# A change to a kernel

A Trainium2 kernel in raw Bass. Each change is traced through the code before it is run; then its result is given, and at the end why.

## The inputs

From the reference program:

~~~python
D_MODEL = 1024
BATCH = 1
SEQ = 512
DEPTH = 2
HEAD_DIM = 64
N_HEADS = 16
DIL_WINDOWS = (128, 512, 2048)
DIL_RATES = (1, 4, 16)
N_DIL = 3
N_KV_HEADS = 2
CMP_STRIDE = 16
CMP_LEN = 32
CMP_HIDDEN = 128
SEL_BLOCK = 64
N_SELECT = 16
SLIDE_WINDOW = 512
D_FF = 2816
Q_BLOCK = 128
ROPE_THETA = 10000.0
EPS = 1e-6
DEPTH_2 = 1
D_MIX = D_MODEL
D_LRU = D_MIX // 2
D_CONV = D_MIX - D_LRU
LRU_HEADS = 8
LRU_HEAD_DIM = D_LRU // LRU_HEADS
LRU_CONV_WIDTH = 4
LRU_C = 8.0
LRU_A_MIN = 0.9
LRU_A_MAX = 0.999
CONV_GROUPS = 8
CONV_GROUP_DIM = D_CONV // CONV_GROUPS
CONF_KERNEL = 31
PEER_HEADS = 8
PEER_N_KEYS = 128
PEER_N_EXPERTS = PEER_N_KEYS ** 2
PEER_D_QUERY = 256
PEER_HALF = PEER_D_QUERY // 2
PEER_TOPK = 16
PEER_BLOCK = 128
_drawn_inputs = setup_inputs
def setup_inputs(seed=0):
    out = dict(first_inputs(seed))
    for name, value in second_inputs(seed + 1).items():
        if name != "x":
            out[name + "_2"] = value
    return out
def setup_inputs(seed=0):
    import zlib
    import numpy as np
    out = dict(_drawn_inputs(seed))
    spreads = {}
    factors = {'a_q_gain': 6.881,
     'a_k_gain': 7.149,
     'kv_norm_g': 4.644,
     'kv_k_gain': 8.0,
     'b_q_gain': 8.0,
     'lru_b_rg_2': 36.591,
     'lru_b_ig_2': 7.661,
     'conf_norm_g_2': 13.964,
     'conf_norm_b_2': 15.289,
     'beta_lru_2': 17.473,
     'beta_conv_2': 18.682,
     'ffn_norm_g_2': 15.642,
     'final_norm_g_2': 8.694,
     'mix_norm_g_2': 2.744}
    for name, (base, spread) in spreads.items():
        noise = np.random.default_rng([zlib.crc32(name.encode()), seed]).standard_normal(out[name].shape)
        drawn = base * np.exp(spread * noise) if base else spread * noise
        out[name] = __import__('jax').numpy.asarray(drawn.astype(out[name].dtype))
    for name, factor in factors.items():
        out[name] = (out[name] * factor).astype(out[name].dtype)
    return out
~~~

## The kernel

This version passes the check below. Parts that the changes do not touch are left out, as marked.

~~~python
import concourse.bass as bass
import numpy as np
from concourse import mybir
from contextlib import ExitStack
F32 = mybir.dt.float32
F32R = mybir.dt.float32r
BF16 = mybir.dt.bfloat16
U32 = mybir.dt.uint32
ALU = mybir.AluOpType
ACT = mybir.ActivationFunctionType
AX = mybir.AxisListType
P = 128
T = 512
D = 1024
KT = D // P
DFF = 2816
FT = DFF // P
HD = 64
NH = 16
NEG = -1.0e30
EPS = 1e-6
SLAB = 2048
NB = T // P
# ... lines 24 to 39 left out
def scratch(k, ctx, name, shape, dt=F32):
    k.made += 1
    return ctx.enter_context(k.nc.sbuf_tensor(f"{name}_{k.made}", shape, dt))
def signals(k, ctx, prefix, names):
    made = {n: ctx.enter_context(k.nc.semaphore(prefix + n)) for n in names}
    ctx.callback(lambda: [k.nc.gpsimd.sem_clear(sem) for sem in made.values()])
    return made
# ... lines 47 to 93 left out
class Ada:
    def __init__(self, k, ctx, base, ring=ADA_RING):
# ... lines 96 to 116 left out
        k, ve = self.k, self.k.nc.vector
# ... lines 118 to 122 left out
        k, ve = self.k, self.k.nc.vector
# ... lines 124 to 128 left out
    def gains(self, groups):
        k, ve = self.k, self.k.nc.vector
# ... lines 131 to 145 left out
def stage_init(k, d):
    nc = k.nc
    with ExitStack() as ctx:
        par_in, const, ones = signals(k, ctx, "init_", ("par_in", "const", "ones")).values()
        ada = Ada(k, ctx, 0, 2 * KT)
        ring = scratch(k, ctx, "norm_ring", [P, 2, T])
        blk = ctx.enter_context(nc.Block(no_gpsimd_drain=True))
        @blk.sync
        def _(sp):
            sp.dma_start(k.h[:], d["x"]).then_inc(const, 16)
            sp.dma_start(k.cols[:], d["cols"]).then_inc(par_in, 16)
            sp.dma_start(k.ident[:], d["ident"]).then_inc(const, 16)
            sp.wait_ge(const, 32)
            sp.sem_inc(k.n["h"], KT)
            sp.wait_ge(k.init_in[11], 16)
            load_slab(k, sp, 0, 0)
            load_slab(k, sp, 0, 1)
        @blk.gpsimd
        def _(gp):
            ada.load_c(gp, d)
            for m in range(2 * KT):
                ada.load(gp, d, 0, m)
        @blk.scalar
        def _(act):
            ada.silu_c(act)
            for t in range(KT):
                norm_square(k, act, t, t, ring)
            norm_warm(k, act)
            norm_std(k, act)
            split_hi(k, 0, 0)
        @blk.tensor
        def _(pe):
            pe.sem_inc(k.slab_used, 2)
            pe.wait_ge(ones, 1)
            for t in range(KT):
                norm_sum(k, pe, t, ring)
        @blk.vector
        def _(ve):
            ve.sem_inc(k.raw_free, 2)
            ada.credit(ve)
            nc.vector.memset(k.ones[:], 1.0).then_inc(ones, 1)
            ve.wait_ge(ada.s["c"], 1)
            for m in range(2 * KT):
                ada.add(0, m)
                if m == KT:
                    ve.wait_ge(par_in, 16)
                    ada.columns(0, 0)
                if m == 12:
                    norm_rinv(k, ve)
            ada.columns(0, 1)
            ada.gains(2)
            split_lo(k, 0, 0)
# ... lines 198 to 218 left out
        last = k.nc.tensor.matmul(bank(k, SUM_BANK, 1, b), total[:, b * P:(b + 1) * P], k.ones[:, 0:1],
                                  start=b == 0, stop=b == NB - 1)
# ... lines 221 to 224 left out
        last = k.nc.tensor.matmul(bank(k, SUM_BANK, 1, b), ring[:, n % 2, b * P:(b + 1) * P], k.ones[:, 0:1],
                                  start=n == 0 and b == 0, stop=n == KT - 1 and b == NB - 1)
    last.then_inc(k.n["summed"], 1)
def norm_warm(k, act):
    k.nc.scalar.activation(k.r4[:, 2, 0:1], k.ident[:, 0:1], ACT.Sqrt)
# ... lines 230 to 233 left out
    V = k.nc.vector
# ... lines 235 to 241 left out
        last = k.nc.tensor.matmul(bank(k, rb, P, b * P), k.r4[:, 1, b:b + 1].to_broadcast([P, P]), k.ident[:],
                                  start=True, stop=True)
# ... lines 244 to 251 left out
def norm_low(k, ve, stage, gain, shift, rb, permuted=False, between=None):
    V = k.nc.vector
    ve.wait_ge(k.n["r"], k.heads + 1)
    def scaled(t):
        if t > 1:
            ve.wait_ge(k.n["lo"], KT * k.heads + t - 1)
        src, r, dst = k.h[:, t, :], bank(k, rb), stage[:, t % 2, :]
        if permuted:
            src = src.rearrange("p (m r) -> p r m", r=4)
            r = r.rearrange("p (m r) -> p r m", r=4)
            dst = dst.rearrange("p (r m) -> p r m", r=4)
        V.scalar_tensor_tensor(dst, src, gain[:, t:t + 1], r, ALU.mult, ALU.mult).then_inc(k.n["scaled"], 1)
# ... lines 264 to 282 left out
        last = mm(out, k.whi[:, slot, c:c + P], k.xl[:, t, :], start=False, stop=t == KT - 1)
# ... lines 284 to 293 left out
        last = mm(out, k.xl[:, t, r * P:(r + 1) * P], k.whi[:, slot, c:c + n], start=False, stop=t == KT - 1)
    return last
def stage_ffn(k, name, norm, gate, d=None, ada_base=None):
# ... lines 297 to 311 left out
        blk = ctx.enter_context(nc.Block(no_gpsimd_drain=True))
# ... lines 313 to 319 left out
        def _(sp):
            two_step(sp, n_in + n_out, lambda i, c: load_slab(k, sp, i, c), f + 2)
        if ada:
            @blk.gpsimd
            def _(gp):
                ada.load_c(gp, d)
                with gp.Fori(0, 3) as i:
                    for m in range(2 * KT):
                        ada.load(gp, d, i, m)
        @blk.scalar
        def _(act):
            def up(i, c, it):
                act.wait_ge(k.slab_used, 2 * i + f + c + 3)
                act.wait_ge(hid_lo, 2 * i + c + 1)
                nc.scalar.activation(sil[:, c % 2, :], bank(k, c % 2), ACT.Silu).then_inc(silu_ready, 1)
                act.wait_ge(prod_ready, 2 * i + c + 3)
                nc.scalar.activation(hh[:, bass.ds(2 * i + c, 1), :], sil[:, c % 2:c % 2 + 1, :],
                                     ACT.Copy).then_inc(hid_hi, 1)
                split_hi(k, i, f + c + 2)
            norm_high(k, act, sil, norm[1], lambda: split_hi(k, 0, f + 1))
            if ada:
                ada.silu_c(act)
            up_steps(act, up)
            two_step(act, n_out - 1, lambda i, c: split_hi(k, i, c), f + n_in + 2)
            norm_warm(k, act)
            for n, m in enumerate(LAST):
                norm_square(k, act, n, m, sil, total)
            norm_std(k, act)
# ... lines 348 to 433 left out
def bank(k, b, n=T, at=0):
    return k.ps[:, b * T + at:b * T + at + n]
def heads(ap, n=8):
    return ap.rearrange("p (h d) -> p h d", h=n)
def over_heads(ap, n=8):
    return ap.unsqueeze(1).to_broadcast([P, n, ap.shape[1]])
# ... lines 440 to 443 left out
def stage_project_dilated(k, d, hf, norm, qkT, vt, vw, mask):
    nc = k.nc
    f = FIRST["qkv"] + 18 * hf
    with ExitStack() as ctx:
        def sb(name, shape, dt=F32):
            return scratch(k, ctx, name, shape, dt)
# ... lines 450 to 454 left out
        rope, gains = sb("dp_rope", [P, NB, 2, HD]), sb("dp_gains", [P, 6, HD])
        tab = sb("dp_tab", [P, NB, 2, HD])
        s = signals(k, ctx, "dp_", ("const", "proj", "sq", "var", "std", "chain", "freed", "roped", "rot", "tr", "trc", "tab", "kept"))
        blk = ctx.enter_context(nc.Block(no_gpsimd_drain=True))
# ... lines 459 to 464 left out
        def _(sp):
            sp.dma_start(rope[:], d["rope_perm"]).then_inc(s["const"], 16)
            sp.dma_start(gains[:], d["gains"][:, 0:6, :]).then_inc(s["const"], 16)
            if hf == 0:
                sp.dma_start(k.h_dram, k.h[:].rearrange("p k t -> p (k t)")).then_inc(s["kept"], 16)
                sp.dma_start(mask[:], d["mask_dil"]).then_inc(s["kept"], 16)
            two_step(sp, 18, lambda i, c: load_slab(k, sp, i, c), f + 2)
            if hf == 0:
                sp.wait_ge(s["kept"], 32)
        @blk.gpsimd
        def _(gp):
            gp.wait_ge(s["freed"], 16)
            gp.dma_start(k.v_dram.rearrange("r m n -> m r n"), vt[:, 0, :, :]).then_inc(k.v_in, 16)
            gp.wait_ge(k.v_in, 208 * hf + 16)
            for n, (first, _, _) in enumerate(WINDOWS):
                for r in range(NB):
                    gp.dma_start(vw[HD * (r % 2):HD * (r % 2) + HD, n, r // 2, :], k.v_dram[r, first:first + 64, :]).then_inc(k.v_in, 16)
            gp.wait_ge(k.v_in, 208 * hf + 208)
        @blk.tensor
        def _(pe):
            pe.sem_inc(s["tr"], 4)
# ... lines 486 to 525 left out
        def _(act):
            act.sem_inc(s["trc"], 4)
            if hf == 0:
                norm_high(k, act, rot, norm[1])
            with act.Fori(0, 3) as g:
                for c in range(3):
                    split_hi(k, 3 * g, f + 2 * c + 1)
                    if c > 0:
                        for r in range(NB):
                            act.wait_ge(s["tr"], 8 * g + 4 * (c - 1) + r + 5)
                            dst = qkT[:, c - 1, bass.ds(g, 1), :, r * P:(r + 1) * P].rearrange("p a h m -> p (a h) m")
# ... lines 537 to 596 left out
def stage_attend_dilated(k, d, hf, qkT, vt, vw, mask):
    nc = k.nc
    U = 4 * NB
    with ExitStack() as ctx:
        def sb(name, shape, dt=F32):
            return scratch(k, ctx, name, shape, dt)
# ... lines 603 to 606 left out
        kept = k.h[:].rearrange("p k t -> p (k t)").bitcast(F32R).rearrange("p (a k t) -> p a k t", a=2, k=4)
        s = signals(k, ctx, "da_", ("s", "maxed", "neg", "exp", "w", "scaled", "tr", "copied", "pv", "pv0", "high", "o", "back"))
        blk = ctx.enter_context(nc.Block(no_gpsimd_drain=True))
# ... lines 610 to 618 left out
        def _(sp):
            if hf == 1:
                for a, x in ((0, k.xh), (1, k.xl)):
                    sp.dma_start(x[:, 0:4, :].rearrange("p k t -> p (k t)").bitcast(F32),
                                 k.h[:, 4 * a:4 * a + 4, :].rearrange("p k t -> p (k t)")).then_inc(s["back"], 16)
                sp.wait_ge(s["back"], 32)
        @blk.tensor
        def _(pe):
            def scores(u):
# ... lines 628 to 630 left out
                for i in range(4):
                    for h2 in range(2):
                        at = score_bank(u, h2) * T
                        first = max(0, 32 * i - 32)
                        keys = qkT[rows(h2), 1, 0, p, :].rearrange("p (r m) -> p r m", r=NB)[:, :, first:first + 64]
# ... lines 636 to 690 left out
        def _(act):
            A = nc.scalar.activation
            def exps(u, h2):
                act.wait_ge(s["neg"], 2 * u + h2 + 1)
                A(sm[:, u % 3, h2, :], sm[:, u % 3, h2, :], ACT.Exp, scale=HD ** -0.5, bias=ng[:, u % 3, h2:h2 + 1],
                  accum_out=den[:, u % 3, h2:h2 + 1]).then_inc(s["exp"], 1)
            def copies(u, h2):
                p, rq = divmod(u, NB)
                act.wait_ge(s["tr"], 2 * u + h2 + 1)
                if rq == 0 and p:
                    act.wait_ge(s["pv0"], 2 * p - 1 + h2)
                if u > 1:
                    act.wait_ge(s["pv"], 2 * u - 2)
                to = NB + rq % 2
                A(pt[:, h2, rq:to + 1:to - rq, :, :], bank(k, 4 + h2).rearrange("p (a j m) -> p a j m", a=2, j=2), ACT.Copy)\
                    .then_inc(s["copied"], 1)
            def high(p):
                act.wait_ge(s["pv0"], 2 * p + 2)
                A(out_hi(p), bank(k, 6 + p % 2), ACT.Copy).then_inc(s["high"], 1)
            for h2 in range(2):
                exps(0, h2)
            for u in range(U):
                for h2 in range(2):
                    if u + 1 < U:
                        exps(u + 1, h2)
                    if u % NB == 0 and u and h2 == 0:
                        high(u // NB - 1)
                    copies(u, h2)
            high(U // NB - 1)
        @blk.vector
        def _(ve):
# ... lines 722 to 731 left out
                V.tensor_scalar(ng[:, u % 3, h2:h2 + 1], mx[:, u % 3, h2:h2 + 1], -HD ** -0.5, None, ALU.mult).then_inc(s["neg"], 1)
            def scaled(u, h2):
# ... lines 734 to 765 left out
        blk = ctx.enter_context(nc.Block(no_gpsimd_drain=True))
        o = k.h[:].rearrange("p k t -> p (k t)").rearrange("p (r n) -> p r n", r=NB)
        @blk.sync
        def _(sp):
            if attention:
                sp.wait_ge(s["tr"], KT)
            if attention or saved:
                sp.dma_start(k.h[:].rearrange("p k t -> p (k t)"), k.h_dram).then_inc(s["h_back"], 16)
            for c in range(4):
                load_slab(k, sp, 0, f + 2 + c)
# ... lines 776 to 803 left out
        def _(act):
            for kt in range(KT if attention else 0):
                act.wait_ge(s["tr"], kt + 1)
                nc.scalar.activation(k.xh[:, kt, :], bank(k, kt), ACT.Copy).then_inc(s["hi"], 1)
            for kt in range(0 if lru is None else 4):
                act.wait_ge(s["scaled"], kt + 1)
                nc.scalar.activation(k.xh[:, kt, :], lru[:, kt, :], ACT.Copy).then_inc(s["hi"], 1)
            norm_warm(k, act)
            for c in range(4):
                split_hi(k, 0, f + 1 + c)
                for m in range(2 * c - 2, 2 * c) if c else ():
                    norm_square(k, act, m, m, ring, total)
            for m in range(KT - 2, KT):
                norm_square(k, act, m, m, ring, total)
            norm_std(k, act)
# ... lines 819 to 871 left out
def stage_shared_kv(k, d, mod):
    nc = k.nc
    f = FIRST["wkv"]
    NC = 31
    with ExitStack() as ctx:
        def sb(name, shape, dt=F32):
            return scratch(k, ctx, name, shape, dt)
# ... lines 879 to 883 left out
        rope, gains = sb("kv_rope", [P, NB, 2, HD]), sb("kv_gains", [P, 3, HD])
        sq, t, a, b, rot = (sb("kv_" + n, [P, NB, 2, HD]) for n in ("sq", "t", "a", "b", "rot"))
        st = sb("kv_st", [P, 2, 8])
        kT, vn = sb("nsa_kT", [HD, 2, 2, T]), sb("nsa_v", [P, 2, NB, P])
# ... lines 888 to 890 left out
        blk = ctx.enter_context(nc.Block(no_gpsimd_drain=True))
# ... lines 892 to 895 left out
        def _(sp):
            for dst, src in ((w1[:], d["phi_w1"]), (w2[:], d["phi_w2"]), (pos[:], d["cmp_pos"]),
                             (rope[:], d["rope_nat"]), (gains[:], d["gains"][:, 7:10, :])):
                sp.dma_start(dst, src).then_inc(s["const"], 16)
            for c in range(3):
                load_slab(k, sp, 0, f + 2 + c)
            sp.wait_ge(s["freed"], 2)
            sp.dma_start(k.kv_dram["vn"], vn[:]).then_inc(s["kept"], 16)
            sp.wait_ge(s["kt"], 4)
            sp.dma_start(k.kv_dram["kT"], kT[:]).then_inc(s["kept"], 16)
            sp.wait_ge(s["vc"], 1)
            sp.dma_start(k.kv_dram["vc"], vc[:]).then_inc(s["kept"], 16)
            sp.wait_ge(s["kc"], 1)
            sp.dma_start(k.kv_dram["kcT"], kcT[:]).then_inc(s["kept"], 16)
            sp.wait_ge(s["kept"], 64)
# ... lines 911 to 956 left out
        def _(act):
            norm_high(k, act, ct, mod[1], lambda: split_hi(k, 0, f + 1))
            act.wait_ge(k.slab_used, f + 3)
            nc.scalar.activation(ct[:], k.ps[:, 4 * T:6 * T].rearrange("p (i t) -> p i t", i=2),
                                 ACT.Copy).then_inc(s["ct"], 1)
            split_hi(k, 0, f + 2)
            for c in (1, 2):
# ... lines 964 to 968 left out
                if c == 1:
                    act.wait_ge(s["ph1"], 1)
                    for i in range(2):
                        nc.scalar.activation(hid[:, 2 * i:2 * i + 2, :].rearrange("p h c -> p (h c)"),
                                             bank(k, 6, 2 * NC, i * 64), ACT.Silu).then_inc(s["hid"], 1)
                act.wait_ge(s["tr"], c)
# ... lines 975 to 980 left out
            nc.scalar.activation(sq[0:NC, 0], k2, ACT.Square).then_inc(s["sq"], 1)
            act.wait_ge(s["var"], 3)
            nc.scalar.activation(st[0:NC, 0, 0:2], st[0:NC, 0, 0:2], ACT.Sqrt).then_inc(s["std"], 1)
            act.wait_ge(s["trc"], 1)
            nc.scalar.activation(kcT[:], k.ps[0:HD, 6 * T:6 * T + 64].rearrange("p (h c) -> p h c", h=2)[:, :, 0:NC],
                                 ACT.Copy).then_inc(s["kc"], 1)
        @blk.vector
        def _(ve):
            V = nc.vector
            norm_low(k, ve, ct, mod[0], mod[1], SUM_BANK, between=lambda: split_lo(k, 0, f + 1))
            ve.wait_ge(s["const"], 80)
            ve.wait_ge(s["ct"], 1)
            blocks = ct[:].rearrange("p i (c l) -> p i l c", l=16)
            for i in range(2):
                for part in range(2):
                    for odd in range(2):
                        for h in range(2):
                            src = slice(HD * h, HD * h + HD)
# ... lines 999 to 1004 left out
            def norm(c, rows, squares, source, dest, stat, gain):
# ... lines 1006 to 1020 left out
            for c in (1, 2):
                norm(c, P, sq[:].rearrange("p r h d -> p (r h) d"),
                     tok(0, P).rearrange("p r (h d) -> p r h d", h=2), t[:], (st[:, 0, :], st[:, 1, :]),
                     over_heads(gains[:, c, :]))
# ... lines 1025 to 1027 left out
                V.tensor_tensor(a[:], t[:], both(rope[:, :, 0, :]), ALU.mult)
                V.tensor_tensor(b[:, :, :, 0:32], t[:, :, :, 32:64], both(rope[:, :, 1, 0:32]), ALU.mult)
                V.tensor_tensor(b[:, :, :, 32:64], t[:, :, :, 0:32], both(rope[:, :, 1, 32:64]), ALU.mult)\
                    .then_inc(s["mul"], 1)
                ve.wait_ge(s["mul"], c)
                if c == 2:
                    ve.wait_ge(s["tr"], 1)
                V.tensor_tensor(rot[:], a[:], b[:], ALU.add).then_inc(s["rot"], 1)
                if c == 1:
                    split_lo(k, 0, f + 3)
            norm(3, NC, sq[0:NC, 0], k2, t[0:NC, 0], (st[0:NC, 0, 0:2], st[0:NC, 1, 0:2]),
# ... lines 1039 to 1045 stand in the diff
        def sb(name, shape, dt=F32):
# ... lines 1047 to 1069 stand in the diff
            sp.dma_start(blocks[:, :, 0, :], k.kv_dram["vn"].rearrange("p i b (v d) -> p (i b v) d", d=HD)).then_inc(s["kept"], 16)
            for h in range(2):
                sp.dma_start(vcb[32 * h:32 * h + 31, :, HD * h:HD * h + HD], k.kv_dram["vc"]).then_inc(s["kept"], 16)
            for c in range(1, 4):
                load_slab(k, sp, 0, f + 2 + c)
            sp.dma_start(k.h_dram, k.h[:].rearrange("p k t -> p (k t)")).then_inc(s["kept"], 16)
            sp.wait_ge(s["keys_lo"], 1)
# ... lines 1077 to 1094 stand in the diff
                        for pair in range(4):
                            last = nc.tensor.transpose(bank(k, 4 + n % 4, P, pair * P),
                                                       q[:, r, i, pair * P:(pair + 1) * P], k.ident[:])
                        last.then_inc(s["tr"], 1)
            norm_spread(k, pe, SUM_BANK)
            for c in range(2):
                for part in range(2):
                    slab_ready(k, 0, f + 2 * c + part)
                    early = c == 0 and part == 0
                    for j in range(4 if early else 0):
                        last = mm3_tile_moving(k, pe, j, [bank(k, r) for r in range(NB)], f % 2, j * T, T)
# ... lines 1106 to 1111 stand in the diff
                                norm_tile(k, pe, kt)
                            last = mm3_moving(k, bank(k, r), k.xh[:, kt, r * P:(r + 1) * P],
# ... lines 1114 to 1118 left out
                    if part == 1 and c == 0:
                        pe.wait_ge(s["wgl"], 1)
                        out = k.ps[0:48, 4 * T:5 * T]
                        for kt in range(KT):
                            nc.tensor.matmul(out, wgh[:, kt, :], k.xh[:, kt, :], start=kt == 0, stop=False)
                            nc.tensor.matmul(out, wgh[:, kt, :], k.xl[:, kt, :], start=False, stop=False)
                            last = nc.tensor.matmul(out, wgl[:, kt, :], k.xh[:, kt, :], start=False, stop=kt == KT - 1)
                        last.then_inc(s["gates"], 1)
                    if part == 0 and c == 1:
                        pe.wait_ge(s["gT"], 1)
                        for r in range(NB):
                            last = nc.tensor.transpose(bank(k, 5, 48, 64 * r), gT[:, r * P:(r + 1) * P], k.ident[0:48, 0:48])
                        last.then_inc(s["gtr"], 1)
                        pe.wait_ge(s["gcopy"], 1)
                        transposes(0)
# ... lines 1134 to 1177 stand in the diff
                .then_inc(s["tab"], 1)
            for c in range(2):
                if c == 1:
                    split_lo(k, 0, f + 2 * c + 1)
                split_lo(k, 0, f + 2 * c + 2)
# ... lines 1183 to 1189 stand in the diff
                    n = 4 * c + r
                    raw = heads(bank(k, r))
                    ve.wait_ge(s["sq"], n + 1)
                    V.tensor_reduce(ss[:, r, 8 * c:8 * c + 8], heads(sq[:]), AX.X, ALU.add).then_inc(s["red"], 1)
                    if n:
# ... lines 1195 to 1201 stand in the diff
                    V.tensor_tensor(q[:, r, 1, :], a[:], b[:], ALU.add).then_inc(s["q"], 1)
            ve.wait_ge(s["red"], 8)
            V.tensor_scalar(ss[:], ss[:], 1.0 / HD, EPS, ALU.mult, ALU.add).then_inc(s["var"], 1)
            ve.wait_ge(s["std"], 1)
# ... lines 1206 to 1228 stand in the diff
        def head(g):
            return 2 * (g // 4) + g % 2, g % 4 // 2
        def span(b):
            return b * (b + 1) // 2 * P, (b + 1) * P
        def item(g, b):
            return 17 * (g // 4) + 4 * (g % 4) + b + (g % 4 > 2)
        def item_c(p):
            return 17 * p + 12
# ... lines 1237 to 1241 left out
        WIDTH = (T, T, 2 * P)
        def pt_at(g, c, at, n):
# ... lines 1244 to 1270 stand in the diff
                for part in range(2):
                    last = nc.tensor.matmul(bank(k, u % 2, n), qs[:, h % 4, 1, b * P:(b + 1) * P], kk[:, part, at:at + n],
                                            start=part == 0, stop=part == 1)
# ... lines 1274 to 1280 stand in the diff
                    for h2 in range(2):
                        for part in range(2):
                            last = nc.tensor.matmul(bank(k, u % 2, NC, (2 * b + h2) * NC),
                                                    qs[:, (2 * p + h2) % 4, 0, b * P:(b + 1) * P], kc[:, part, at:at + NC],
# ... lines 1285 to 1290 left out
            def turn(g, c):
                if c == 0:
                    pe.wait_ge(s["scaled"], g + 1)
                    pe.wait_ge(s["scaled3"], g + 1)
                to = room(chunk(g, c))
                for kb, at in CHUNKS[c]:
                    for b in range(kb, NB):
                        src = span(b)[0] + kb * P
                        last = nc.tensor.transpose(bank(k, to, P, at + (b - kb) * P), sm[:, g % 4, src:src + P], k.ident[:])
                last.then_inc(s["tr"], 1)
            def turn_c(p):
                pe.wait_ge(s["cscaled"], p + 1)
                to = room(chunk_c(p))
                for b in range(NB):
                    last = nc.tensor.transpose(k.ps[0:2 * NC, to * T + b * P:to * T + (b + 1) * P],
                                               smc[:, p % 2, b, :, :].rearrange("p h n -> p (h n)"), k.ident[:])
                last.then_inc(s["tr"], 1)
# ... lines 1308 to 1321 left out
            def values_c(p):
                pe.wait_ge(s["copied"], chunk_c(p) + 1)
                nc.tensor.matmul(bank(k, 6 + p % 2), vcb[:, p // 4, :], ptc[:, p % 2, :], start=False, stop=False)\
# ... lines 1325 to 1352 left out
                if g % 4 == 2 and ahead:
                    scores_c((g + 4) // 4)
# ... lines 1355 to 1362 stand in the diff
                    act.wait_ge(s["neg"], g + 1)
                A(sm[:, g % 4, at:at + n], sm[:, g % 4, at:at + n], ACT.Exp, scale=rs[:, b, head(g)[0]:head(g)[0] + 1], bias=ng[:, g % 4, b:b + 1],
                  accum_out=den[:, g % 4, b:b + 1]).then_inc(s["exp"], 1)
# ... lines 1366 to 1369 left out
            def scale_last(g):
                at, n = span(3)
                act.wait_ge(s["w"], g + 1)
                A(sm[:, g % 4, at:at + n], sm[:, g % 4, at:at + n], ACT.Copy, scale=w[:, g % 2, 3:4]).then_inc(s["scaled3"], 1)
            def copy(g, c):
                n = chunk(g, c)
                act.wait_ge(s["tr"], n + 1)
                if g > 2:
                    act.wait_ge(s[("pv0", "pv1", "pv2")[c]], (g - 3) // 2 + 1)
                A(pt_at(g, c, 0, WIDTH[c]), bank(k, 2 + n % 4, WIDTH[c]), ACT.Copy).then_inc(s["copied"], 1)
            def copy_c(p):
                n = chunk_c(p)
                act.wait_ge(s["tr"], n + 1)
                if p > 1:
                    act.wait_ge(s["pvc"], p - 1)
                A(ptc[:, p % 2, :], k.ps[0:2 * NC, (2 + n % 4) * T:(3 + n % 4) * T], ACT.Copy).then_inc(s["copied"], 1)
            def out_high(p):
                act.wait_ge(s["pvc"], p + 1)
                act.wait_ge(s["pv2"], 2 * p + 2)
                A(k.xh[:, p, :], bank(k, 6 + p % 2), ACT.Copy).then_inc(s["xh"], 1)
# ... lines 1390 to 1408 left out
        def _(ve):
            V = nc.vector
            def maximum(g, b):
                u = item(g, b)
                at, n = span(b)
                ve.wait_ge(s["s"], u + 1)
                if b == 0 and g > 3:
                    ve.wait_ge(s["tr"], chunk(g - 4, 2) + 1)
                V.tensor_tensor_reduce(out=sm[:, g % 4, at:at + n], in0=bank(k, u % 2, n), in1=causal[:, T - n:T], scale=1.0,
                                       scalar=-3e38, op0=ALU.add, op1=ALU.max, accum_out=mx[:, g % 4, b:b + 1])\
                    .then_inc(s["maxed"], 1)
            def negative(g):
                ve.wait_ge(s["maxed"], item(g, 3) + 1)
                V.scalar_tensor_tensor(ng[:, g % 4, :], mx[:, g % 4, :], -1.0, rs[:, :, head(g)[0]], ALU.mult, ALU.mult)\
                    .then_inc(s["neg"], 1)
            def weights(g):
                h, i = head(g)
                ve.wait_ge(s["exp"], 4 * g + 4)
                if g > 1:
                    ve.wait_ge(s["scaled3"], g - 1)
                V.reciprocal(rd[:, g % 2, :], den[:, g % 4, :]).then_inc(s["rden"], 1)
                ve.wait_ge(s["rden"], g + 1)
                V.tensor_tensor(w[:, g % 2, :], rd[:, g % 2, :], gates[:, :, NH * (1 + i) + h], ALU.mult).then_inc(s["w"], 1)
            def scale(g, b):
# ... lines 1433 to 1435 left out
                last = V.tensor_scalar(sm[:, g % 4, at:at + n], sm[:, g % 4, at:at + n], w[:, g % 2, b:b + 1], None, ALU.mult)
                if b == 2:
# ... lines 1438 to 1444 stand in the diff
                u = item_c(p)
                c = smc[:, p % 2]
                groups = c.rearrange("p b h n -> p (b h) n")
                ve.wait_ge(s["s"], u + 1)
                if p > 1:
                    ve.wait_ge(s["tr"], chunk_c(p - 2) + 1)
                V.tensor_tensor(c, bank(k, u % 2, 2 * NB * NC).rearrange("p (b h n) -> p b h n", b=NB, h=2),
                                mcmp[:].unsqueeze(2).to_broadcast([P, NB, 2, NC]), ALU.add).then_inc(s["maxed"], 1)
                ve.wait_ge(s["maxed"], u + 1)
# ... lines 1454 to 1458 left out
                V.tensor_tensor(groups, groups, flat.unsqueeze(2).to_broadcast([P, 2 * NB, NC]), ALU.subtract)\
                    .then_inc(s["cshift"], 1)
                ve.wait_ge(s["cshift"], p + 1)
                V.tensor_tensor(c, c, rs[:, :, 2 * p:2 * p + 2].unsqueeze(3).to_broadcast([P, NB, 2, NC]), ALU.mult)\
                    .then_inc(s["cneg"], 1)
            def scaled_c(p):
# ... lines 1465 to 1475 left out
                V.tensor_tensor(wc[:], rc[:], gates[:, :, 2 * p:2 * p + 2], ALU.mult).then_inc(s["cw"], 1)
                ve.wait_ge(s["cw"], p + 1)
                V.tensor_tensor(groups, groups, wc[:].rearrange("p b h -> p (b h)").unsqueeze(2)
                                .to_broadcast([P, 2 * NB, NC]), ALU.mult).then_inc(s["cscaled"], 1)
# ... lines 1480 to 1487 stand in the diff
                    weights(g + 2)
                if compressed:
                    if scaling:
                        scale(g + 2, 0)
                        scale(g + 2, 1)
# ... lines 1493 to 1496 left out
                if scaling and not compressed:
                    scale(g + 2, 0)
                    scale(g + 2, 1)
                if ahead:
                    maximum(g + 4, 2)
                if scaling:
                    scale(g + 2, 2)
                if g == -4:
                    staged(1)
                elif g % 2 and (g + 7) // 2 < NH:
                    staged((g + 7) // 2)
# ... lines 1508 to 1515 left out
def stage_nsa(k, d, norm, gate):
    nc = k.nc
    with ExitStack() as ctx:
        qT = scratch(k, ctx, "nsa_qT", [P, 2, 8, T])
        kk = scratch(k, ctx, "nsa_k", [P, 2, 2 * 2 * T], F32R)
        kc = scratch(k, ctx, "nsa_kc", [P, 2, 2 * 32], F32R)
        vz = scratch(k, ctx, "nsa_v", [P, 17 * P])
# ... lines 1523 to 1530 stand in the diff
EARLY = (8, 20, 28)
VE_TAPS = [(tap, t) for tap in range(TAPS) for t in range(3) if t < 2 or tap < TAPS - BY_PE]
# ... lines 1533 to 1537 left out
    V = k.nc.vector
# ... lines 1539 to 1547 left out
    V = k.nc.vector
# ... lines 1549 to 1567 left out
    V = k.nc.vector
# ... lines 1569 to 1576 left out
def stage_mixer_in(k, d, norm, z, glu, acc, diag, xc, ls, consts, mx):
    nc = k.nc
    f = FIRST["win"]
    with ExitStack() as ctx:
        sig = scratch(k, ctx, "mi_sig", [P, 4, T])
        s = signals(k, ctx, "mi_", ("read", "sig", "pad", "glu"))
        blk = ctx.enter_context(nc.Block(no_gpsimd_drain=True))
        @blk.sync
        def _(sp):
            two_step(sp, 8, lambda i, c: load_slab(k, sp, i, c), f + 2)
            for dst, name in consts:
                sp.dma_start(dst[:], d[name]).then_inc(mx["const"], 16)
        @blk.tensor
        def _(pe):
            def step(i, c, first=False):
                slab_ready(k, i, f + c)
                pe.wait_ge(s["read"], 2 * i + c + 1)
                for kt in range(KT if first else 0):
                    last = mm3_tile(k, pe, kt, [bank(k, 2 * (c % 2)), bank(k, 2 * (c % 2) + 1)], (f + c) % 2,
                                    [kt * 256, kt * 256 + P])
                for half in range(0 if first else 2):
                    for kt in range(KT):
                        last = mm3(k, bank(k, 2 * (c % 2) + half), (f + c) % 2, kt * 256 + half * P, k.xh[:, kt, :],
                                   k.xl[:, kt, :], kt == 0, kt == KT - 1)
                last.then_inc(k.slab_used, 1)
            norm_spread(k, pe, SUM_BANK)
            step(0, 0, True)
            step(0, 1)
            two_step(pe, 6, step, 2)
# ... lines 1606 to 1675 left out
def stage_branches(k, z, y, glu, acc, diag, xc, wgt, gones, rows, sel, ls, mx):
    nc = k.nc
    with ExitStack() as ctx:
# ... lines 1679 to 1691 left out
        blk = ctx.enter_context(nc.Block(no_gpsimd_drain=True))
# ... lines 1693 to 1817 left out
        def _(ve):
# ... lines 1819 to 1847 left out
            def scaled(t):
# ... lines 1849 to 1930 left out
def stage_peer(k, d, norm, out):
# ... lines 1932 to 1935 left out
    with ExitStack() as ctx:
        def into(stack):
            return lambda name, shape, dt=F32: scratch(k, stack, name, shape, dt)
        sb = into(ctx)
# ... lines 1940 to 1949 left out
        with ExitStack() as part:
            sb = into(part)
            keys = sb("pr_keys", [P, 16, P])
# ... lines 1953 to 1981 left out
        blk = ctx.enter_context(nc.Block(no_gpsimd_drain=True))
# ... lines 1983 to 2080 left out
        def query(pe, i, c, n):
            slab_ready(k, i, n)
            first = isinstance(i, int)
# ... lines 2084 to 2118 left out
        def values(pe, h, j, first=False, final=False):
# ... lines 2120 to 2189 left out
        def _(act):
# ... lines 2191 to 2219 left out
            def gates_out(i, q):
# ... lines 2221 to 2223 left out
                dst = g[:, q // 8, :, 4 * (q % 8):4 * (q % 8) + 4].rearrange("p i t -> p t i")
# ... lines 2225 to 2536 left out
def constants(np):
# ... lines 2538 to 2541 left out
    rope = np.stack([np.concatenate([c, c], 1), np.concatenate([-s, s], 1)], 1)
# ... lines 2543 to 2552 left out
    return dict(
        rope_perm=rope.reshape(P, 4, 2, HD), rope_nat=rope.reshape(NB, P, 2, HD).transpose(1, 0, 2, 3),
        mask_dil=np.concatenate([band, np.broadcast_to(np.concatenate([rate4, rate16], 1)[:, None], (P, NB, 256))], 2),
        mask_causal=np.concatenate([np.zeros((P, 384)), rate4], 1),
        mask_cmp=np.where((ends[None, None, :] <= t[:, :, None]) & (np.arange(32) < 31), 0.0, NEG),
# ... lines 2558 to 2562 left out
def lru_blocks(np, a):
    w = np.zeros((P, 2, 2, 4, P), np.float32)
    for j, name in enumerate(("lru_w_rg_2", "lru_w_ig_2")):
        src = np.asarray(a[name], np.float32)[0].reshape(2, 4, 2, HD, HD)
# ... lines 2567 to 2569 left out
def more_layouts(np, a):
    f = np.float32
    gains = np.concatenate([a["a_q_gain"][0], a["a_k_gain"][0], a["b_q_gain"], a["kv_k_gain"]], 0).astype(f)
    out = constants(np)
    out.update(
        gains=np.broadcast_to(gains[None], (P, 10, HD)),
        keys=np.asarray(a["peer_sub_keys_2"], f).reshape(16, P, P).transpose(2, 0, 1),
        lru_w=lru_blocks(np, a),
        w_gate=np.asarray(a["b_w_qg"][0][:, 1024:], f).reshape(KT, P, 48).transpose(1, 0, 2),
# ... lines 2579 to 2587 left out
def build(nc, d, out):
# ... lines 2589 to 2591 left out
    with ExitStack() as ctx:
        def sb(name, shape, dt=F32):
            return ctx.enter_context(nc.sbuf_tensor(name, shape, dt))
# ... lines 2595 to 2605 left out
        k.raw = sb("raw", [P, 2, SLAB])
        k.whi = sb("w_hi", [P, 2, SLAB], F32R)
        k.wlo = sb("w_lo", [P, 2, SLAB], F32R)
        k.ps = ctx.enter_context(nc.psum_tensor("ps", [P, 8 * T], F32))
# ... lines 2610 to 2622 left out
        k.kv_dram = {n: nc.dram_tensor(f"{n}_dram", shape, F32).ap() for n, shape in (
# ... lines 2624 to 2707 left out
~~~

## The check

Each version is built for the chip and then run in the instruction-level simulator with its race detector on. The run must end, and the outputs must be finite and agree with the reference within bounds. A version can fail by a data race, a semaphore race, a deadlock, NaN or inf, wrong values, a read of memory that it has not written, or a refusal by the build. The simulator fills memory that was never written with NaN and refuses most reads of bytes that still belong to an earlier tile.

## Change 1, to the kernel above

~~~diff
--- before.py
+++ after.py
@@ -1039,7 +1039,9 @@
                  gains[0:NC, 0, :].unsqueeze(1).to_broadcast([NC, 2, HD]))
             V.tensor_copy(vc[:].rearrange("p h d -> p (h d)"), k.ps[0:NC, 7 * T + P:7 * T + 2 * P]).then_inc(s["vc"], 1)
     k.heads += 1
-def stage_project_nsa(k, d, norm, qT, gates, rs, kk, kc, vz, vcb):
+def own_rows(h):
+    return slice(HD * (h % 2), HD * (h % 2) + HD), slice(HD - HD * (h % 2), P - HD * (h % 2))
+def stage_project_nsa(k, d, norm, qT, gates, rs, kk, kc, vz, vcb, qs, causal, mcmp):
     nc = k.nc
     f = FIRST["wq"]
     with ExitStack() as ctx:
@@ -1047,23 +1049,28 @@
             return scratch(k, ctx, name, shape, dt)
         sq, a, b = (sb("nq_" + n, [P, T]) for n in ("sq", "a", "b"))
         q = sb("nq_q", [P, NB, 2, T])
-        gT = sb("nq_gT", [48, T])
         rope, tab = sb("nq_rope", [P, NB, 2, HD]), sb("nq_tab", [P, NB, 2, HD])
-        wg, wgh, wgl = sb("nq_wg", [P, KT, 48]), sb("nq_wgh", [P, KT, 48], F32R), sb("nq_wgl", [P, KT, 48], F32R)
-        gains = sb("nq_gains", [P, 1, HD])
+        gT = rope[0:48].rearrange("p r a n -> p (r a n)")
+        wgh, wgl = sb("nq_wgh", [P, KT, 48], F32R), sb("nq_wgl", [P, KT, 48], F32R)
+        wg = q[:, 3, 0, 0:KT * 48].rearrange("p (k n) -> p k n", k=KT)
+        gains, gain_row = sb("nq_gains", [P, 1, HD]), sb("nq_gcol", [P, 8])
         ss = sb("nq_ss", [P, NB, NH])
-        kT, kcp = sb("nq_kT", [HD, 2, 2, T]), sb("nq_kcp", [HD, 2, 32])
+        kT, kcp = q[0:HD, 1:3, :, :], sb("nq_kcp", [HD, 2, 32])
         s = signals(k, ctx, "nq_", ("zero", "keys", "keys_hi", "keys_lo", "const", "proj", "sq", "red", "var", "std", "freed", "mul",
-              "q", "tr", "trc", "tab", "wgh", "wgl", "gates", "gT", "gtr", "gcopy", "kept"))
+              "q", "q0", "tr", "trc", "tab", "wgh", "wgl", "gates", "gT", "gtr", "gcopy", "kept", "masks", "qhi0", "qhi"))
         blk = ctx.enter_context(nc.Block(no_gpsimd_drain=True))
         def wait_proj(eng, c, r):
             eng.wait_ge(*((s["proj"], 3 * c + r + 1) if r < 3 else (k.slab_used, f + 2 * c + 4)))
         @blk.sync
         def _(sp):
-            for dst, src in ((rope[:], d["rope_nat"]), (gains[:], d["gains"][:, 6:7, :]), (wg[:], d["w_gate"])):
+            for dst, src in ((rope[:], d["rope_nat"]), (gains[:], d["gains"][:, 6:7, :]), (wg, d["w_gate"])):
                 sp.dma_start(dst, src).then_inc(s["const"], 16)
             load_slab(k, sp, 0, f + 2)
-            sp.dma_start(kT[:], k.kv_dram["kT"]).then_inc(s["keys"], 16)
+            for h in range(2):
+                sp.dma_start(gain_row[HD * h:HD * h + HD, 0:1], d["gains"][0:1, 6, :].rearrange("a d -> d a")).then_inc(s["const"], 16)
+            sp.dma_start(causal[:], d["mask_causal"]).then_inc(s["masks"], 16)
+            sp.dma_start(mcmp[:], d["mask_cmp"]).then_inc(s["masks"], 16)
+            sp.dma_start(kT, k.kv_dram["kT"]).then_inc(s["keys"], 16)
             sp.wait_ge(s["zero"], 4)
             sp.dma_start(kcp[:, :, 0:31], k.kv_dram["kcT"]).then_inc(s["keys"], 16)
             blocks = vz[:, HD:HD + 16 * P].rearrange("p (n a d) -> p n a d", a=2, d=HD)
@@ -1077,18 +1084,26 @@
             sp.dma_start(kk[HD:P].bitcast(F32), kk[0:HD].bitcast(F32)).then_inc(s["kept"], 16)
             sp.dma_start(kc[HD:P].bitcast(F32), kc[0:HD].bitcast(F32)).then_inc(s["kept"], 16)
             sp.wait_ge(s["kept"], 96)
+            sp.wait_ge(s["masks"], 32)
         @blk.gpsimd
         def _(gp):
             nc.gpsimd.memset(kcp[:], 0.0).then_inc(s["zero"], 1)
             nc.gpsimd.memset(vcb[:], 0.0).then_inc(s["zero"], 1)
             nc.gpsimd.memset(vz[:, 0:16 * P].rearrange("p (n a d) -> p n a d", a=2, d=HD)[:, :, 0, :], 0.0).then_inc(s["zero"], 1)
             nc.gpsimd.memset(vz[:, 16 * P:16 * P + HD], 0.0).then_inc(s["zero"], 1)
+            gp.wait_ge(s["trc"], 8)
+            for h in range(1, 4):
+                own, _ = own_rows(h)
+                nc.gpsimd.tensor_copy(qs[own, h, :, :], qT[own, :, h // 2, :]).then_inc(s["qhi"], 1)
+            gp.wait_ge(s["qhi"], 3)
         @blk.tensor
         def _(pe):
             def transposes(c):
                 for r in range(NB):
-                    pe.wait_ge(s["q"], 4 * c + r + 1)
+                    pe.wait_ge(s["q0"], 4 * c + r + 1)
                     for i in range(2):
+                        if i:
+                            pe.wait_ge(s["q"], 4 * c + r + 1)
                         n = 8 * c + 2 * r + i
                         if n >= 4:
                             pe.wait_ge(s["trc"], n - 3)
@@ -1106,6 +1121,7 @@
                     for r in range(NB):
                         if part == 0 and c == 1:
                             pe.wait_ge(s["freed"], r + 1)
+                            pe.wait_ge(s["q0"], r + 1)
                         for j in range(0 if early else 4):
                             kt = 4 * part + j
                             if c == 0 and r == 0:
@@ -1134,44 +1150,55 @@
             transposes(1)
         @blk.scalar
         def _(act):
-            def copies(c):
-                for n in range(8 * c, 8 * c + 8):
-                    r, i = divmod(n - 8 * c, 2)
+            def copies(first, last):
+                for n in range(first, last):
+                    c, (r, i) = n // 8, divmod(n % 8, 2)
                     act.wait_ge(s["tr"], n + 1)
                     nc.scalar.activation(qT[:, i, 4 * c:4 * c + 4, r * P:(r + 1) * P], heads(bank(k, 4 + n % 4), 4),
-                                         ACT.Copy).then_inc(s["trc"], 1)
+                                         ACT.Copy, scale=1.0 if i else gain_row[:, 0:1]).then_inc(s["trc"], 1)
             norm_high(k, act, q[:, 0], norm[1], lambda: split_hi(k, 0, f + 1))
-            act.wait_ge(s["const"], 48)
-            nc.scalar.activation(wgh[:], wg[:], ACT.Copy).then_inc(s["wgh"], 1)
+            act.wait_ge(s["const"], 80)
+            nc.scalar.activation(wgh[:], wg, ACT.Copy).then_inc(s["wgh"], 1)
             for c in range(2):
                 if c == 1:
                     act.wait_ge(s["gates"], 1)
-                    nc.scalar.activation(gT[:], k.ps[0:48, 4 * T:5 * T], ACT.Sigmoid).then_inc(s["gT"], 1)
+                    act.wait_ge(s["tab"], 1)
+                    nc.scalar.activation(gT, k.ps[0:48, 4 * T:5 * T], ACT.Sigmoid).then_inc(s["gT"], 1)
                     split_hi(k, 0, f + 2 * c + 1)
                     act.wait_ge(s["gtr"], 1)
                     nc.scalar.activation(gates[:, :, 0:48], bank(k, 5, 4 * 64).rearrange("p (r n) -> p r n", r=NB)[:, :, 0:48],
                                          ACT.Copy).then_inc(s["gcopy"], 1)
-                    copies(0)
+                    copies(0, 8)
+                    own, _ = own_rows(0)
+                    act.wait_ge(s["trc"], 8)
+                    nc.scalar.activation(qs[own, 0, :, :], qT[own, :, 0, :], ACT.Copy).then_inc(s["qhi0"], 1)
                 split_hi(k, 0, f + 2 * c + 2)
                 if c == 0:
                     act.wait_ge(s["keys"], 32)
                     nc.scalar.activation(kc[0:HD, 0, :], kcp[:].rearrange("p v n -> p (v n)"), ACT.Copy)
-                    nc.scalar.activation(kk[0:HD, 0, :], kT[:].rearrange("p b v t -> p (b v t)"), ACT.Copy).then_inc(s["keys_hi"], 1)
+                    nc.scalar.activation(kk[0:HD, 0, :], kT.rearrange("p b v t -> p (b v t)"), ACT.Copy).then_inc(s["keys_hi"], 1)
                 for r in range(NB):
                     n = 4 * c + r
                     wait_proj(act, c, r)
+                    if c == 1:
+                        act.wait_ge(s["tr"], 2 * r + 1)
+                    elif r == 0:
+                        act.wait_ge(s["keys_lo"], 1)
+                    nc.scalar.activation(q[:, r, 0, :], bank(k, r), ACT.Copy).then_inc(s["q0"], 1)
                     if n:
                         act.wait_ge(s["red"], n)
                     nc.scalar.activation(sq[:], bank(k, r), ACT.Square).then_inc(s["sq"], 1)
+            norm_warm(k, act)
+            copies(8, 14)
             act.wait_ge(s["var"], 1)
             nc.scalar.activation(rs[:], ss[:], ACT.Sqrt).then_inc(s["std"], 1)
-            copies(1)
+            copies(14, 16)
         @blk.vector
         def _(ve):
             V = nc.vector
             norm_low(k, ve, q[:, 0], norm[0], norm[1], SUM_BANK, between=lambda: split_lo(k, 0, f + 1))
             ve.wait_ge(s["wgh"], 1)
-            V.tensor_tensor(wgl[:], wg[:], wgh[:].bitcast(F32), ALU.subtract).then_inc(s["wgl"], 1)
+            V.tensor_tensor(wgl[:], wg, wgh[:].bitcast(F32), ALU.subtract).then_inc(s["wgl"], 1)
             V.tensor_tensor(tab[:, :, 0, :], rope[:, :, 0, :], gains[:].to_broadcast([P, NB, HD]), ALU.mult)
             V.tensor_tensor(tab[:, :, 1, 0:32], rope[:, :, 1, 0:32], gains[:, :, 32:64].to_broadcast([P, NB, 32]), ALU.mult)
             V.tensor_tensor(tab[:, :, 1, 32:64], rope[:, :, 1, 32:64], gains[:, :, 0:32].to_broadcast([P, NB, 32]), ALU.mult)\
@@ -1183,7 +1210,7 @@
                 if c == 0:
                     ve.wait_ge(s["keys_hi"], 1)
                     V.tensor_tensor(kc[0:HD, 1, :], kcp[:].rearrange("p v n -> p (v n)"), kc[0:HD, 0, :].bitcast(F32), ALU.subtract)
-                    V.tensor_tensor(kk[0:HD, 1, :], kT[:].rearrange("p b v t -> p (b v t)"), kk[0:HD, 0, :].bitcast(F32),
+                    V.tensor_tensor(kk[0:HD, 1, :], kT.rearrange("p b v t -> p (b v t)"), kk[0:HD, 0, :].bitcast(F32),
                                     ALU.subtract).then_inc(s["keys_lo"], 1)
                     ve.wait_ge(s["tab"], 1)
                 for r in range(NB):
@@ -1195,7 +1222,6 @@
                         ve.wait_ge(s["q"], n)
                     if c == 1:
                         ve.wait_ge(s["tr"], 2 * r + 2)
-                    V.tensor_tensor(heads(q[:, r, 0, :]), raw, over_heads(gains[:, 0, :]), ALU.mult)
                     rope_mul(V, raw, heads(a[:]), heads(b[:]), tab[:, r, 0, :], tab[:, r, 1, :]).then_inc(s["mul"], 1)
                     ve.wait_ge(s["mul"], n + 1)
                     ve.sem_inc(s["freed"], 1)
@@ -1206,23 +1232,24 @@
             V.reciprocal(ss[:], rs[:]).then_inc(s["var"], 1)
             ve.wait_ge(s["var"], 2)
             V.tensor_scalar(rs[:], ss[:], HD ** -0.5, None, ALU.mult)
+            own, other = own_rows(0)
+            ve.wait_ge(s["qhi0"], 1)
+            V.tensor_tensor(qs[other, 0, :, :], qT[own, :, 0, :], qs[own, 0, :, :].bitcast(F32), ALU.subtract)
     k.heads += 1
-def stage_attend_nsa(k, d, qT, gates, rs, kk, kc, vz, vcb):
+def stage_attend_nsa(k, d, qT, gates, rs, kk, kc, vz, vcb, qs, causal, mcmp):
     nc = k.nc
     NC, G, PAIRS = 32, 2 * NH, NH // 2
     with ExitStack() as ctx:
         def sb(name, shape, dt=F32):
             return scratch(k, ctx, name, shape, dt)
-        qs = sb("na_q", [P, 4, 2, T], F32R)
         sm = sb("na_sm", [P, 4, 10 * P])
         smc = sb("na_smc", [P, 2, NB, 2, NC])
         ptc = sb("na_ptc", [2 * NC, 2, T])
-        causal, mcmp = sb("na_causal", [P, T]), sb("na_cmp", [P, NB, NC])
         mx, ng, den = sb("na_mx", [P, 4, NB]), sb("na_ng", [P, 4, NB]), sb("na_den", [P, 4, NB])
         rd, w = sb("na_rd", [P, 2, NB]), sb("na_w", [P, 2, NB])
         mc, dc, rc, wc = (sb("na_" + n, [P, NB, 2]) for n in ("mc", "dc", "rc", "wc"))
         pt = k.h[:].rearrange("p k t -> p (k t)")
-        s = signals(k, ctx, "na_", ("const", "qhi0", "qhi", "staged", "s", "maxed", "neg", "exp", "rden", "w", "scaled", "scaled3", "cshift",
+        s = signals(k, ctx, "na_", ("qhi", "staged", "s", "maxed", "neg", "exp", "rden", "w", "scaled", "scaled3", "cshift",
                                     "tr", "copied", "pv0", "pv1", "pv2", "pvc", "cmax", "cclamp", "cneg", "cexp", "csum", "cden", "crd", "cw",
                                     "cscaled", "xh", "o"))
         blk = ctx.enter_context(nc.Block(no_gpsimd_drain=True))
@@ -1244,27 +1271,22 @@
             at += (g % 3) * 10 * P + c * T
             return pt[:, at:at + n]
         def queries(h):
-            own, other = slice(HD * (h % 2), HD * (h % 2) + HD), slice(HD - HD * (h % 2), P - HD * (h % 2))
+            own, other = own_rows(h)
             return own, other, qT[own, :, h // 2, :]
-        @blk.sync
-        def _(sp):
-            sp.dma_start(causal[:], d["mask_causal"]).then_inc(s["const"], 16)
-            sp.dma_start(mcmp[:], d["mask_cmp"]).then_inc(s["const"], 16)
         @blk.gpsimd
         def _(gp):
-            for h in range(1, NH):
+            for h in range(4, NH):
                 own, _, src = queries(h)
-                if h >= 4:
-                    gp.wait_ge(s["s"], item(4 * ((h - 4) // 2) + 2 + h % 2, 3) + 1)
-                    gp.wait_ge(s["s"], item_c((h - 4) // 2) + 1)
+                gp.wait_ge(s["s"], item(4 * ((h - 4) // 2) + 2 + h % 2, 3) + 1)
+                gp.wait_ge(s["s"], item_c((h - 4) // 2) + 1)
                 nc.gpsimd.tensor_copy(qs[own, h % 4, :, :], src).then_inc(s["qhi"], 1)
         @blk.tensor
         def _(pe):
             def scores(g, b):
                 h, i = head(g)
                 u = item(g, b)
-                if b == 0 and i == 0:
-                    pe.wait_ge(s["staged"], h + 1)
+                if b == 0 and i == 0 and h > 0:
+                    pe.wait_ge(s["staged"], h)
                 if u > 1:
                     pe.wait_ge(s["maxed"], u - 1)
                 n, at = (b + 1) * P, (2 * i + h // 8) * T
@@ -1274,7 +1296,7 @@
                 last.then_inc(s["s"], 1)
             def scores_c(p):
                 u = item_c(p)
-                pe.wait_ge(s["staged"], 2 * p + 2)
+                pe.wait_ge(s["staged"], 2 * p + 1)
                 pe.wait_ge(s["maxed"], u - 1)
                 at = p // 4 * NC
                 for b in range(NB):
@@ -1355,8 +1377,6 @@
         @blk.scalar
         def _(act):
             A = nc.scalar.activation
-            own, _, src = queries(0)
-            A(qs[own, 0, :, :], src, ACT.Copy).then_inc(s["qhi0"], 1)
             def exps(g, b):
                 at, n = span(b)
                 if b == 0:
@@ -1438,7 +1458,8 @@
                     last.then_inc(s["scaled"], 1)
             def staged(h):
                 own, other, src = queries(h)
-                ve.wait_ge(*((s["qhi"], h) if h else (s["qhi0"], 1)))
+                if h > 3:
+                    ve.wait_ge(s["qhi"], h - 3)
                 V.tensor_tensor(qs[other, h % 4, :, :], src, qs[own, h % 4, :, :].bitcast(F32), ALU.subtract)\
                     .then_inc(s["staged"], 1)
             def shifted_c(p):
@@ -1480,8 +1501,6 @@
             def out_low(p):
                 ve.wait_ge(s["xh"], p + 1)
                 V.tensor_tensor(k.xl[:, p, :], bank(k, 6 + p % 2), k.xh[:, p, :].bitcast(F32), ALU.subtract).then_inc(s["o"], 1)
-            staged(0)
-            ve.wait_ge(s["const"], 32)
             for g in range(-4, G):
                 scaling, ahead, compressed = 0 <= g + 2 < G, g + 4 < G, g % 4 == 3 and g + 1 < G
                 if scaling:
@@ -1523,8 +1542,10 @@
         vcb = scratch(k, ctx, "nsa_vc", [64, 2, P])
         gates = scratch(k, ctx, "nsa_gates", [P, NB, 64])
         rs = scratch(k, ctx, "nsa_rs", [P, NB, NH])
-        stage_project_nsa(k, d, norm, qT, gates, rs, kk, kc, vz, vcb)
-        stage_attend_nsa(k, d, qT, gates, rs, kk, kc, vz, vcb)
+        qs = scratch(k, ctx, "nsa_q", [P, 4, 2, T], F32R)
+        causal, mcmp = scratch(k, ctx, "nsa_causal", [P, T]), scratch(k, ctx, "nsa_cmp", [P, NB, 32])
+        stage_project_nsa(k, d, norm, qT, gates, rs, kk, kc, vz, vcb, qs, causal, mcmp)
+        stage_attend_nsa(k, d, qT, gates, rs, kk, kc, vz, vcb, qs, causal, mcmp)
     stage_out_projection(k, "bwo", gate, attention=False, saved=True)
 TAPS, MARGIN = 31, 15
 BY_PE = 12
~~~

### Trace

**Step 1. Inventory.**
- Head: `own_rows(h)` is added. `stage_project_nsa` gains `qs`, `causal`, `mcmp`.
- Buffers: `gT` becomes a view of `rope[0:48]`, `wg` a view of `q[:,3,0,0:384]`, `kT` a view of `q[0:HD,1:3]`; `gain_row` [P,8] is new. Semaphores `q0`, `masks`, `qhi0`, `qhi` are new.
- SP: two `gain_row` DMAs (`const` to 80), two mask DMAs, a wait on `masks` 32.
- GpSimd: waits `trc` 8, copies heads 1..3 into `qs`.
- PE: `transposes` waits `q0` and then `q`; the c=1 projection also waits `q0`.
- ACT: `copies(first, last)` scales i=0 by `gain_row`; ACT now writes `q[:,r,0,:]`; `norm_warm` is added; the last copies split 8..13 and 14..15.
- Vector: the raw-query multiply goes; head 0's low part is added at the end.
- Attend: head 0 staging, mask DMAs and their waits go; `staged` and `qhi` thresholds move.
- `stage_nsa`: allocates `qs`, `causal`, `mcmp`.

**Step 2. Views.** `q` is [P,4,2,512]. `q[0:64,1:3]` is [64,2,2,512], contiguous per partition, as the merge `p b v t -> p (b v t)` needs. `wg` needs 8*48=384 of 512 floats. `rope` holds 4*2*64=512 floats, matching [48,512]. The norm stage buffer is `q[:,0]`, so its two slots do not meet r=1, 2 or 3. The shapes fit.

**Step 3. Can ACT overwrite `kT` or `wg` too early?** Its first write, `q[:,0,0,:]`, follows `act.wait_ge(s["keys_lo"], 1)` at c=0, r=0. Vector issues `wgl`, the table ops and the key subtracts before that increment, and the Trainium skill (PSUM) calls its queue strict FIFO. `wg` and `kT` have then been read by both engines, as ACT's own reads precede. Vector's first write into `kT` bytes, `q[:,1,1,:]`, comes after its own `mul` waits for n=0 and n=1, past the key subtract. ACT's reads are covered by `keys_hi`. Norm reads of `q[:,0]` precede `wgl` on Vector and `wgh` on ACT. Closed.

**Step 4. Does `gT` overwrite `rope` while it is read?** The three table ops read `rope`; the last increments `tab`. ACT now has `act.wait_ge(s["tab"], 1)` before the sigmoid. `rope` has no later printed reader: `rope_mul` takes `tab`. That line closes it.

**Step 5. `const` count.** rope, gains, wg and two `gain_row` halves give 5*16=80, and ACT waits 80 before `wgh`. The gain DMAs follow `load_slab(k, sp, 0, f + 2)`. Could that load wait for something behind ACT's wait? Its two-slot raw slot is that of slab f. This stage starts splitting at f+1, inside the norm and before ACT's wait, so slab f was split earlier. The body of `load_slab` is left out. No cycle shows.

**Step 6. Gain values and operand.** Index 6 of `gains` is `b_q_gain` after three and three. Partitions 0..63 and 64..127 both receive the 64 gains. A transposed pair has partition = 64*(head parity)+d, so `gain_row[:,0:1]` is the right gain for i=0. For i=1 the gain is already in `tab`. A per-partition scale on ACTIVATE is legal by the Trainium skill (ScalarE: Activation LUTs), and `scale_last` uses it with Copy. The DMA source is [64,1] against a [64,1] destination. It is small and slow, but in bounds.

**Step 7. `q0` handshakes.** ACT gives 8 increments. c=0, r=0: `q0`=1, PE transposes n=0, then waits `q` 1 for n=1. r=3: `q0` 4, `q` 4, n=6 and 7. At c=1, r=0 ACT waits `tr` 1, r=3 waits 7, meaning n=6 has been read; `copies(0, 8)` already required 8. Vector's i=1 write still waits `tr` 2r+2. The last trip waits `q0` 8 and `q` 8. Counts agree.

**Step 8. PSUM banks 0..3.** At c=1 PE waits `freed` r+1 and `q0` r+1 before bank r. `freed` follows Vector's `mul`, which follows `sq` for that bank. So ACT's copy and square and Vector's reads have all ended. Does ACT's new copy of bank r meet Vector? Vector is then at n-1, in bank r-1 (or bank 3 against bank 0). The square follows the copy in order and Vector starts on `sq`. No same-bank overlap.

**Step 9. Final copies and deadlock.** After n=7's square, `copies(8, 14)` needs `tr` 14, hence `q` 7. Vector needs only `sq` up to 7 for that, all issued already. PE at n=14 needs `trc` 11 and at n=15 needs 12; both lie within 14. ACT then takes `var`, which Vector gives without these copies, and ends with 14 and 15 on banks 6 and 7. `norm_warm` writes only `r4[:,2,0:1]` from ACT. No cycle.

**Step 10. Early staging.** The first eight copies write pairs 0..3 for both i and all r. `qs` head 0 waits `trc` 8 on ACT; GpSimd waits the same for heads 1..3 (pairs 0,1,1). Later copies write pairs 4..7, disjoint. Vector waits `qhi0`, then writes `qs[64:128,0]`. GpSimd waits `qhi` 3 itself, which matters since the block skips its drain. Vector's last write has no increment; the block end must order it, as it must for the adjacent final write of `rs`. Masks are covered by `sp.wait_ge(s["masks"], 32)`.

**Step 11. Attend counts.** `staged(1)` brings 1, and `scores` for h waits h, so h=1 waits 1 and h=15 waits 15. `scores_c(p)` uses heads 2p and 2p+1 and waits 2p+1: p=0 waits 1, p=7 waits 15. GpSimd's h=4 gives `qhi` 1, `staged(4)` waits 1; h=15 gives 12, waits 12. Calls: g=-4 gives 1, g=-3 gives 2, g=-1 gives 3, g=23 gives 15. Heads 1..3 need no wait after step 10. Slot reuse at h=4 still waits PE's `s` for both score kinds. No printed line uses the removed `const` or `qhi0`.

**Step 12. Space.** Project locals: 6144+16384+4096+3072+256+32+256+256=30496 bytes. Shared additions are 16384+2048+512=18944, together 49440. Old attend held 27008+18944=45952, so this stage pair's peak grows by 3488. Printed residents: h, xh, xl taken at 16384 each, slabs 49152, nsa tensors 60672, total 158976; plus 49440 is 208416. Against about 212992 usable (Trainium skill, SBUF), 4576 remain for ident, ones, cols and others whose shapes are left out. The sum cannot be finished, and nothing printed exceeds the limit.

**Step 13. Weighing.** No race, cycle or value fault is found. The riskiest access is ACT's write of `q[:,r,0,:]` over live `kT` and `wg` bytes, closed by `act.wait_ge(s["keys_lo"], 1)`. What remains is the thin space margin and the [64,1] DMA. The forecast is a pass.

Verdict before the run: it passes the check (chance of passing: 82 in 100).

### Result

The version passed the check. It also gave the right result on a Trainium2 chip.

## Why change 1 passed

A near version failed with a data race:

~~~text
PsumBankConflict: PSUM bank conflict (core 0): Activation READ(ps) and the earlier DVE READ(ps) both use PSUM bank 0, partitions 0-31, and nothing orders them: the earlier instruction is DVE instruction #1461 and engine Activation is only synchronized with DVE instructions through #1457.
Prior Instruction I-12369 : DVE TensorTensor out=[dt.float32@nq_b_81_set+32:[[512, 128], [64, 8], [1, 32]]] in=[dt.float32@ps_set:[[4096, 128], [64, 8], [1, 32]], dt.float32@nq_tab_84_set+96:[[512, 128], [0, 8], [1, 32]]] op=AluOpType.mult  update:S[nq_mul]++1
[cut]
~~~

From that version to this one:

~~~diff
--- before.py
+++ after.py
@@ -1181,7 +1181,4 @@
                     n = 4 * c + r
                     wait_proj(act, c, r)
-                    if n:
-                        act.wait_ge(s["red"], n)
-                    nc.scalar.activation(sq[:], bank(k, r), ACT.Square).then_inc(s["sq"], 1)
                     if c == 1:
                         act.wait_ge(s["tr"], 2 * r + 1)
@@ -1189,4 +1186,7 @@
                         act.wait_ge(s["keys_lo"], 1)
                     nc.scalar.activation(q[:, r, 0, :], bank(k, r), ACT.Copy).then_inc(s["q0"], 1)
+                    if n:
+                        act.wait_ge(s["red"], n)
+                    nc.scalar.activation(sq[:], bank(k, r), ACT.Square).then_inc(s["sq"], 1)
             norm_warm(k, act)
             copies(8, 14)
~~~

The easiest break is the raw-query read, moved from Vector to ACT: both engines read `bank(k, r)`. ACT issues `nc.scalar.activation(q[:, r, 0, :], bank(k, r), ACT.Copy).then_inc(s["q0"], 1)` before the `ACT.Square` whose `.then_inc(s["sq"], 1)` releases Vector's `ve.wait_ge(s["sq"], n + 1)`. ACT's queue is strict FIFO, so when `sq` reaches n+1 both ACT reads of the bank have ended. ACT's next copy is in another bank. PE reuses the bank at c == 1 only after `freed` r+1 and `q0` r+1.

In the near version the Square came first and signalled `sq`; the Copy followed. Vector could start `rope_mul` on bank 0 while ACT still had the Copy to do. The message names exactly that kind of pair: an Activation READ of bank 0 against the third product of `rope_mul`, the one with `update:S[nq_mul]++1`. The ACT instruction is not printed, but the printed waits leave only this Copy: `sq` orders the Square before that product, and ACT's reads of the bank at c == 1 come after `freed`.

The deciding rule, in the message and on the Trainium skill's PSUM page, is that ScalarE and VectorE may not touch one bank and quadrant together, reads against reads included. This version also gave the right result on the chip; the near version on a chip is not run.

The trace in hindsight. The forecast was right. Step 8 decided it: "The square follows the copy in order and Vector starts on sq" is the order the near version lacked. Step 13 named the write over `kT` and `wg` as riskiest; step 3 closes that too. Recounted: `const` 80, `trc` 11 and 12, `staged` 15, `qhi` 12, and 30496, 49440, 3488 and 208416 bytes all hold. One clause of step 8 is too narrow: when ACT issues the copy for n it has waited only for `red` n-1, so at c == 0 Vector may still be in the products of n-2, not only at n-1. That is bank r-2, still another bank, so the step's conclusion stands. Step 5 rested on the left-out body of `load_slab`, step 10 on the block end ordering Vector's last write, step 12 on unprinted residents. The result settles that the build fits and that the small gain DMAs work.

To carry over. When a read of a PSUM bank moves to another engine, check that the increment that lets the second engine read the same bank is on that read or on a compute instruction issued after it, or that the moved read waits for the other engine's read, because two reads by ScalarE and VectorE also conflict.
